# A change to a kernel

A Trainium2 kernel in raw Bass. Each change is traced through the code before it is run; then its result is given, and at the end why.

## The inputs

From the reference program:

~~~python
D_MODEL = 2048
BATCH = 1
SEQ = 256
DEPTH = 2
N_A_LAYERS = DEPTH // 2
N_B_LAYERS = DEPTH - N_A_LAYERS
EXPAND = 2
D_INNER = EXPAND * D_MODEL
HG_KEY_DIM = 128
HG_HEADS = D_MODEL // HG_KEY_DIM
HG_KEY_TOTAL = HG_HEADS * HG_KEY_DIM
HG_VAL_DIM = D_INNER // HG_HEADS
HG_CHUNK = 64
MLA_HEADS = 32
Q_LORA = 768
KV_LORA = 512
NOPE_DIM = 128
ROPE_DIM = 64
V_DIM = 128
ATTN_BLOCK = 128
ROPE_THETA = 10000.0
EPS = 1e-6
kernel_name = "yoco_hgrn2_mla_hybrid"
_drawn_inputs = setup_inputs
def setup_inputs(seed: int = 0) -> dict:
    key = jax.random.key(seed)
    ks = jax.random.split(key, 20)
    def w(k, shape, fan_in):
        return jax.random.normal(k, shape, jnp.float32) * fan_in ** -0.5
    def gain(k, shape):
        return 1.0 + 0.02 * jax.random.normal(k, shape, jnp.float32)
    hg_in_cols = 2 * HG_KEY_TOTAL + 2 * D_INNER
    return {
        "x": jax.random.normal(ks[0], (BATCH, SEQ, D_MODEL), jnp.float32),
        "norm_g": gain(ks[1], (DEPTH, D_MODEL)),
        "hg_w_in": w(ks[2], (N_A_LAYERS, D_MODEL, hg_in_cols), D_MODEL),
        "hg_g_norm": gain(ks[3], (N_A_LAYERS, HG_VAL_DIM)),
        "hg_w_out": w(ks[4], (N_A_LAYERS, D_INNER, D_MODEL), D_INNER),
        "hg_lb": 0.5 * jax.random.normal(ks[5], (DEPTH, HG_KEY_TOTAL), jnp.float32),
        "kv_in_norm_g": gain(ks[6], (D_MODEL,)),
        "w_kv_down": w(ks[7], (D_MODEL, KV_LORA + ROPE_DIM), D_MODEL),
        "kv_norm_g": gain(ks[8], (KV_LORA,)),
        "w_kv_up": w(ks[9], (KV_LORA, MLA_HEADS * (NOPE_DIM + V_DIM)), KV_LORA),
        "mla_w_in": w(ks[10], (N_B_LAYERS, D_MODEL, Q_LORA + D_INNER), D_MODEL),
        "mla_q_norm_g": gain(ks[11], (N_B_LAYERS, Q_LORA)),
        "mla_w_q_up": w(ks[12], (N_B_LAYERS, Q_LORA, MLA_HEADS * (NOPE_DIM + ROPE_DIM)), Q_LORA),
        "mla_w_out": w(ks[13], (N_B_LAYERS, D_INNER, D_MODEL), D_INNER),
        "final_norm_g": gain(ks[14], (D_MODEL,)),
    }
def setup_inputs(seed=0):
    import zlib
    import numpy as np
    out = dict(_drawn_inputs(seed))
    spreads = {}
    factors = {'hg_g_norm': 5.983,
     'kv_in_norm_g': 8.0,
     'kv_norm_g': 8.0,
     'mla_q_norm_g': 8.0,
     'final_norm_g': 2.785}
    for name, (base, spread) in spreads.items():
        noise = np.random.default_rng([zlib.crc32(name.encode()), seed]).standard_normal(out[name].shape)
        drawn = base * np.exp(spread * noise) if base else spread * noise
        out[name] = __import__('jax').numpy.asarray(drawn.astype(out[name].dtype))
    for name, factor in factors.items():
        out[name] = (out[name] * factor).astype(out[name].dtype)
    return out
~~~

## The kernel

This version passes the check below. Parts that the changes do not touch are left out, as marked.

~~~python
import concourse.bass as bass
from concourse import mybir
from contextlib import ExitStack
TOKENS = 256
TILES = TOKENS // 128
D_MODEL = 2048
D_INNER = 4096
KEY_DIM = 128
HG_HEADS = 16
HG_VAL = 256
MLA_HEADS = 32
Q_LORA = 768
KV_LORA = 512
NOPE = 128
ROPE = 64
V_DIM = 128
# ... lines 17 to 20 left out
KT = D_MODEL // 128
KT_INNER = D_INNER // 128
KT_Q = Q_LORA // 128
KT_C = KV_LORA // 128
UNIT = 1024
UNIT_Q = 1152
RING = 4
AHEAD = 3
STEPS = 8
A_UNITS = 24
# ... lines 31 to 43 stand in the diff
SCORES_AT = (16, 17, 18, 19)
OUT_AT = 21
CONST_COLS = 128 + 128 + 256 + 256 + 384
LEVEL_COLS = 64
# ... lines 48 to 54 stand in the diff
    ACT = mybir.ActivationFunctionType
    AX = mybir.AxisListType
    ds = bass.ds
    ctx = ExitStack()
    with ctx:
        def sb(name, shape, dt=fp32, stack=ctx):
            return stack.enter_context(nc.sbuf_tensor(name, shape, dt))
        def sem(name):
            return ctx.enter_context(nc.semaphore(name))
# ... lines 64 to 74 left out
        cos_sb = const_sb[:, 256:512]
        sin_sb = const_sb[:, 512:768]
        causal = const_sb[:, 768:1152]
        g_hg = gain_sb[:, 0:KT]
        g_mla = gain_sb[:, KT:2 * KT]
        g_kvin = gain_sb[:, 2 * KT:3 * KT]
        g_c = gain_sb[:, 3 * KT:3 * KT + KT_C]
        g_q = gain_sb[:, 3 * KT + KT_C:3 * KT + KT_C + KT_Q]
        at = 3 * KT + KT_C + KT_Q
        g_o = gain_sb[:, at:at + 2]
        lb_in = gain_sb[:, at + 2:at + 2 + 2 * HG_HEADS]
        sums = sb("sums", [128, 16])
        rnorm = sb("rnorm", [128, 8])
        ms = sb("ms", [128, 8])
        r_x = sb("r_x", [128, TILES])
        r_h = sb("r_h", [128, TILES])
# ... lines 91 to 116 left out
        cqT_hi = sb("cqT_hi", [128, KT_Q, TOKENS], f32r, stack=b_mem)
        cqT_lo = sb("cqT_lo", [128, KT_Q, TOKENS], f32r, stack=b_mem)
# ... lines 119 to 121 left out
        rot_sb = sb("rot_sb", [128, 2, TOKENS], stack=b_mem)
        k_even = sb("k_even", [128, TOKENS], stack=b_mem)
        k_odd = sb("k_odd", [128, TOKENS], stack=b_mem)
# ... lines 125 to 133 left out
        cq_nat = [v_sb[:, :, :].rearrange("p t n -> p (t n)")[:, 0:Q_LORA],
                  gate_b[:, :, :].rearrange("p t n -> p (t n)")[:, 0:Q_LORA]]
        f_mem = ExitStack()
        h_fin = sb("h_fin", [128, TILES, D_MODEL], stack=f_mem)
        final_sb = sb("final_sb", [128, D_MODEL], stack=f_mem)
        f_mem.close()
        ps = ctx.enter_context(nc.psum_tensor("ps", [128, 8 * 512], fp32))
        def bank(b, n=1):
            return ps[:, b * 512:(b + n) * 512]
# ... lines 143 to 148 left out
        h_stored = sem("h_stored")
        h_back = [sem(f"h_back{g}") for g in range(GROUPS)]
        gain_back = sem("gain_back")
        out_stored = sem("out_stored")
        hi_ready = sem("hi_ready")
        lo_ready = sem("lo_ready")
        unit_done = sem("unit_done")
# ... lines 156 to 160 left out
        factor_ready = sem("factor_ready")
# ... lines 162 to 193 left out
        y_lo = sem("y_lo")
        stream_turned = sem("stream_turned")
        stream_hi = sem("stream_hi")
        stream_lo = sem("stream_lo")
# ... lines 198 to 204 stand in the diff
        c_scaled = sem("c_scaled")
        c_turned = sem("c_turned")
        c_hi = sem("c_hi")
        c_lo = sem("c_lo")
        kr_raw = sem("kr_raw")
        kr_rot = sem("kr_rot")
        kr_step = sem("kr_step")
        cq_sum = sem("cq_sum")
# ... lines 213 to 236 left out
        def slot(base, n):
            return (base + n) % RING
        def known(v):
            return isinstance(v, int)
        def lo_part(dve, dst, src, gain, high):
            return dve.scalar_tensor_tensor(out=dst, in0=src, scalar=gain, in1=high.bitcast(fp32),
                                            op0=ALU.mult, op1=ALU.subtract)
        def b_cols(n):
            return UNIT_Q if 4 <= n % B_UNITS < 8 else UNIT
        def halves(ap, level):
            m = 1 << level
# ... lines 248 to 263 stand in the diff
                return None
            width = UNIT // rows
            return [(gain[:, kt + e:kt + e + 1], slice(e * width, (e + 1) * width)) for e in range(rows)]
        def unit_number(base, i, per, n):
# ... lines 268 to 271 left out
        def _(sp):
            x_rows = x.rearrange("(t p) n -> p t n", p=128)
            def load_x(g, done):
                sp.dma_start(h[:, :, g * 512:(g + 1) * 512], x_rows[:, :, g * 512:(g + 1) * 512]).then_inc(done, 16)
            def load(unit, s, src, cols):
                if not known(unit) or unit >= RING:
# ... lines 278 to 286 stand in the diff
            for n in range(RING, 2 * RING):
                load(n, n - RING, w_a[n], UNIT)
            sp.dma_start(const_sb[:, 128:], consts[:, 128:]).then_inc(const_ready, 16)
            sp.dma_start(mask_sb[:, :], masks).then_inc(const_ready, 16)
            with sp.Fori(2, STEPS * A_UNITS // RING) as i:
                for n in range(RING):
                    load(i * RING + n, n, w_a[i * RING + n], UNIT)
# ... lines 294 to 312 stand in the diff
                    load(j * B_UNITS + (B0 + n), slot(B0, n), src, b_cols(n))
# ... lines 314 to 320 stand in the diff
                    sp.dma_start(h_fin[:, :, cols], h_store.rearrange("(t p) n -> p t n", p=128)[:, :, cols]).then_inc(h_back[i - 2], 16)
                if i == 2 + GROUPS:
# ... lines 323 to 334 stand in the diff
            pool.wait_ge(half_ready, 1)
            def rsqrt(dst, n, done):
                pool.tensor_tensor(dst[:, 0:n], ms[:, 0:n], minus_half[:, 0:n], ALU.pow).then_inc(done, 1)
            pool.wait_ge(mean_done, 1)
            rsqrt(r_x, TILES, norm_ready)
            def a_step(j):
                pool.memset(behind[:, :], 0.0).then_inc(behind_clear, 1)
                pool.wait_ge(behind_clear, j + 1)
                for level in range(LEVELS - 1):
# ... lines 344 to 347 left out
                    shape = [128, PAIR // (2 * m), m]
                    pool.tensor_tensor(to_first, to_first, f_second[:, :, m - 1:m].to_broadcast(shape),
                                       ALU.add).then_inc(behind_added, 1)
                    pool.wait_ge(behind_added, j * (LEVELS - 1) + (level + 1))
                    pool.tensor_tensor(f_second, f_second, f_first[:, :, m - 1:m].to_broadcast(shape),
                                       ALU.add).then_inc(range_ready, 1)
# ... lines 354 to 361 left out
            pool.wait_ge(c_ms, 2)
            pool.wait_ge(y_ready, STEPS)
            rsqrt(rnorm, TILES, c_norm)
            pool.wait_ge(c_ms, 4)
            pool.wait_ge(c_scaled, TILES)
# ... lines 367 to 370 left out
        def _(act):
            def split_hi(base, i, per, n, cols=UNIT):
                s = slot(base, n)
                turn = (base + n - s) // RING + 1
                act.wait_ge(raw_ready[s], i * (per // RING * 16) + 16 * turn)
                if not known(i) or base + i * per + n >= RING:
                    act.wait_ge(unit_done, i * per + (base + n - RING + 1))
                for gain, at in unit_gains(unit_number(base, i, per, n)) or [(1.0, slice(0, cols))]:
                    last = act.activation(w_hi[:, s, at], w_raw[:, s, at], ACT.Copy, scale=gain)
                last.then_inc(hi_ready, 1)
            def mean(n, src, width, done):
                act.activation(ms[:, 0:n], src, ACT.Copy, scale=1.0 / width, bias=EPS).then_inc(done, 1)
            def c_mean(src, square, done):
                for t in range(TILES):
                    act.activation(ms[:, t:t + 1], src[:, t:t + 1], ACT.Copy, scale=r_h2[:, square, t:t + 1],
                                   bias=EPS).then_inc(done, 1)
            def x_hi(pair):
                act.wait_ge(turned, pair + 1)
                for e in range(2):
                    kt = 2 * pair + e
                    act.activation(nT_hi[:, kt, :], bank(x_bank(pair))[:, e * TOKENS:(e + 1) * TOKENS], ACT.Copy,
                                   scale=g_hg[:, kt:kt + 1]).then_inc(n_hi, 1)
            def x_squares(g):
                act.wait_ge(x_ready[g], 16)
                for t in range(TILES):
                    if g >= 2:
# ... lines 397 to 405 stand in the diff
            def y_out(jp):
                def gate_sigmoid():
                    act.wait_ge(unit_done, jp * A_UNITS + A_UNITS)
                    for t in range(TILES):
                        last = act.activation(gate[:, t, :], bank(4 + t), ACT.Sigmoid, scale=r_x[:, t:t + 1])
# ... lines 411 to 418 left out
            def a_step(j, first):
                if not first:
                    gate_sigmoid, turned_hi = y_out(j - 1)
                for n in range(A_UNITS):
# ... lines 423 to 458 left out
                    if n == 17:
                        act.wait_ge(unit_done, j * A_UNITS + 16)
# ... lines 461 to 475 left out
            def h_squares(g, stream, done):
                for t in range(TILES):
                    act.wait_ge(h_ready, TILES * (done - 1) + t + 1)
                    act.activation(bank(6 + t), stream[:, t, g * 512:(g + 1) * 512], ACT.Square,
                                   accum_out=sums[:, 8 + 4 * t + g:9 + 4 * t + g]).then_inc(h_sq, 1)
# ... lines 481 to 485 left out
            for g in range(GROUPS):
                for n in range(O_UNITS):
                    split_hi(WO0, g, O_UNITS, n + AHEAD)
                    if g == 0 and n == 0:
                        gate_sigmoid()
                    if g == 0 and n == 2:
                        turned_hi()
                    if g and n == 1:
# ... lines 494 to 500 stand in the diff
                if n == 1:
                    turned_stream_hi(GROUPS - 1)
                if n == 2:
                    act.wait_ge(h_sum, 2)
                    mean(TILES, h_sums[:, :], D_MODEL, mean_done)
                if n == 7:
                    act.wait_ge(unit_done, KV0 + 8)
                    act.wait_ge(stream_lo, GROUPS)
                    for t in range(TILES):
                        act.activation(bank(5 + t), bank(t), ACT.Square, accum_out=sums[:, t:t + 1]).then_inc(c_sq, 1)
                    act.wait_ge(c_sq, 2)
                    act.wait_ge(square_ready, 3)
# ... lines 513 to 530 stand in the diff
                    for t in range(TILES):
                        last = act.activation(gate_b[:, t, :], bank(2 + t), ACT.Sigmoid, scale=r_h[:, t:t + 1])
                    last.then_inc(gbsig_ready, 1)
                def turned_hi():
                    act.wait_ge(ybturn_done, jp + 1)
                    act.activation(aT_hi[:, ds(jp * 4, 4), :].rearrange("p c t -> p (c t)"), bank(6, 2), ACT.Copy).then_inc(yb_hi, 1)
                return gate_sigmoid, turned_hi
            def b_step(j, first):
                if not first:
                    gate_sigmoid, turned_hi = yb_out(j - 1)
                for n in range(B_UNITS):
                    split_hi(B0, j, B_UNITS, n + AHEAD, b_cols(n + AHEAD))
                    if n == 0 and not first:
                        gate_sigmoid()
                    if n == 1:
                        act.wait_ge(unit_done, j * B_UNITS + (B0 + 2))
                        act.activation(k_nope[:, :, :].rearrange("p h t -> p (h t)"), bank(0, 2), ACT.Copy).then_inc(kn_ready, 1)
# ... lines 548 to 554 stand in the diff
                    if n == 7:
                        act.wait_ge(unit_done, j * B_UNITS + (B0 + 8))
                        act.activation(q_rope[:, :, :].rearrange("p h t -> p (h t)"), bank(0), ACT.Copy).then_inc(qr_raw, 1)
                    if n in (12, 14):
# ... lines 559 to 562 left out
                    if n in (10, 12):
                        pair = (10, 12).index(n)
                        act.wait_ge(neg_ready, j * 2 + (pair + 1))
                        for i in range(2):
                            for t in range(TILES):
                                cols = prob[:, i, 128 * t:128 + 256 * t]
                                last = act.activation(cols, cols, ACT.Exp, scale=ATT_SCALE, bias=row_max[:, pair, t, i:i + 1],
                                                      accum_out=row_sum[:, pair, 2 * i + t:2 * i + t + 1])
# ... lines 571 to 589 left out
        def _(dve):
            def split_lo(base, i, per, n, cols=UNIT):
                s = slot(base, n)
                dve.wait_ge(hi_ready, i * per + (base + n + 1))
                gains = unit_gains(unit_number(base, i, per, n))
                if gains is None:
                    last = dve.tensor_tensor(w_lo[:, s, 0:cols], w_raw[:, s, 0:cols], w_hi[:, s, 0:cols].bitcast(fp32),
                                             ALU.subtract)
                for gain, at in gains or []:
                    last = lo_part(dve, w_lo[:, s, at], w_raw[:, s, at], gain, w_hi[:, s, at])
                last.then_inc(lo_ready, 1)
# ... lines 601 to 612 left out
            def lower_bounds():
                dve.wait_ge(lb_exp, 1)
                dve.tensor_tensor(lb_tmp[:, 2, :], lb_tmp[:, 0, :], lb_tmp[:, 1, :], ALU.add).then_inc(lb_step, 1)
# ... lines 616 to 618 left out
                dve.tensor_tensor(lb[:, :], lb_tmp[:, 0, :], lb_tmp[:, 2, :], ALU.mult).then_inc(lb_step, 1)
                dve.wait_ge(lb_step, 6)
                dve.tensor_scalar(one_lb[:, :], lb[:, :], -1.0, 1.0, ALU.mult, ALU.add).then_inc(lb_step, 1)
# ... lines 622 to 626 left out
            def take_factor(b, norm):
                dve.wait_ge(factor_done, norm)
                dve.tensor_copy(row_factor[:, :], bank(b)[:, 0:TOKENS]).then_inc(factor_ready, 1)
                dve.wait_ge(factor_ready, norm)
            def by_factor(dst, src, heads):
                return dve.tensor_tensor(dst.rearrange("p (i t) -> p i t", i=heads), src.rearrange("p (i t) -> p i t", i=heads),
                                         row_factor[:, None, :].to_broadcast([128, heads, TOKENS]), ALU.mult)
            def stream_sum(squares_done, squares, done):
                dve.wait_ge(squares_done, squares)
# ... lines 636 to 644 stand in the diff
            def y_out(jp):
                def gated():
                    dve.wait_ge(gsig_ready, jp + 1)
                    for t in range(TILES):
                        last = dve.scalar_tensor_tensor(out=gate[:, t, :], in0=bank(4 + t), scalar=r_x[:, t:t + 1],
# ... lines 650 to 653 left out
                    for t in range(TILES):
                        for e in range(2):
                            cols = gate[:, t, e * HG_VAL:(e + 1) * HG_VAL]
# ... lines 657 to 668 left out
            def a_step(j, first):
                def decayed(level):
# ... lines 671 to 675 left out
                    dve.tensor_tensor(second_half, second_half, halves(qT[:, :], level)[1], ALU.mult).then_inc(qk_ready, 1)
                def take_scores(blk):
# ... lines 678 to 682 left out
                    for level in range(LEVELS - 1):
                        dve.wait_ge(att_step, j * (4 * (LEVELS - 1)) + (blk * (LEVELS - 1) + level + 1))
                        at = 128 + level * LEVEL_COLS
# ... lines 686 to 693 left out
                for n in range(A_UNITS):
# ... lines 695 to 709 left out
                    if n == 7:
# ... lines 711 to 713 left out
                        by_factor(logf[:, :], bank(1), 2).then_inc(f_ready, 1)
                        by_factor(qT[:, :], bank(0), 2).then_inc(q_ready, 1)
# ... lines 716 to 730 left out
            def residual(g, stream, loaded, banks, done):
                dve.wait_ge(loaded, 16)
                dve.wait_ge(unit_done, done)
                for t in range(TILES):
                    cols = stream[:, t, g * 512:(g + 1) * 512]
                    dve.tensor_tensor(cols, bank(banks + t), cols, ALU.add).then_inc(h_ready, 1)
# ... lines 737 to 742 left out
            for g in range(GROUPS):
                for n in range(O_UNITS):
                    split_lo(WO0, g, O_UNITS, n + AHEAD)
                    if g == 0 and n == 0:
                        gated()
                    if g == 0 and n == 2:
                        turned_lo()
                    if g and n == 0:
# ... lines 751 to 757 stand in the diff
                if n == 1:
                    turned_stream_lo(GROUPS - 1)
                    stream_sum(h_sq, TILES * GROUPS, 2)
                if n == 3:
                    factor_diagonal(r_h, 2)
                    dve.tensor_tensor(r_h2[:, 0, :], r_h[:, :], r_h[:, :], ALU.mult).then_inc(square_ready, 1)
                    dve.wait_ge(square_ready, 1)
                    for i, width in ((1, KV_LORA), (2, Q_LORA)):
                        dve.tensor_scalar(r_h2[:, i, :], r_h2[:, 0, :], 1.0 / width, None, ALU.mult).then_inc(square_ready, 1)
                if n == 5:
                    take_factor(7, 2)
                if n == 7:
                    dve.wait_ge(c_norm, 1)
                    for t in range(TILES):
                        dve.tensor_scalar(c_nat[:, t, :], bank(t), rnorm[:, t:t + 1], r_h[:, t:t + 1],
# ... lines 773 to 800 stand in the diff
                    for t in range(TILES):
                        last = dve.scalar_tensor_tensor(out=gate_b[:, t, :], in0=bank(2 + t), scalar=r_h[:, t:t + 1],
                                                        in1=gate_b[:, t, :], op0=ALU.mult, op1=ALU.mult)
                    last.then_inc(bsilu_ready, 1)
# ... lines 805 to 807 left out
                    for pair in range(2):
                        for i in range(2):
                            for t in range(TILES):
                                m = 2 * pair + i
                                cols = gate_b[:, t, m * V_DIM:(m + 1) * V_DIM]
                                at = (4 + pair) * 512 + (2 * i + t) * V_DIM
# ... lines 814 to 823 left out
            def b_step(j, first):
                def row_maxima(pair):
# ... lines 826 to 828 left out
                    dve.tensor_tensor(prob[:, :, :], bank(4 + 2 * pair, 2).rearrange("p (i n) -> p i n", i=2)[:, :, 0:384],
                                      causal[:, None, :].to_broadcast([128, 2, 384]), ALU.add).then_inc(score_masked, 1)
# ... lines 831 to 835 left out
                    dve.tensor_scalar(row_max[:, pair, :, :], row_max[:, pair, :, :], -ATT_SCALE, None,
                                      ALU.mult).then_inc(neg_ready, 1)
                if not first:
                    gated, turned_lo = yb_out(j - 1)
                for n in range(B_UNITS):
                    split_lo(B0, j, B_UNITS, n + AHEAD, b_cols(n + AHEAD))
                    if n == 0 and not first:
                        gated()
# ... lines 844 to 851 stand in the diff
                        dve.wait_ge(unit_done, j * B_UNITS + (B0 + 4))
                        dve.tensor_copy(v_sb[:, :, :].rearrange("p t n -> p (t n)"), bank(2, 2)).then_inc(v_ready, 1)
                    if n == 7:
                        dve.wait_ge(unit_done, j * B_UNITS + (B0 + 8))
                        dve.tensor_copy(q_nope[:, :, :].rearrange("p h t -> p (h t)"), bank(4, 2)).then_inc(qn_ready, 1)
                    if n == 8:
                        dve.wait_ge(qr_rot, j + 1)
                        dve.tensor_tensor(rot_sb[:, :, :], bank(1).rearrange("p (i t) -> p i t", i=2),
                                          sin_sb[:, None, :].to_broadcast([128, 2, TOKENS]), ALU.mult).then_inc(qr_step, 1)
                        dve.tensor_tensor(q_rope[:, :, :], q_rope[:, :, :],
                                          cos_sb[:, None, :].to_broadcast([128, 2, TOKENS]), ALU.mult).then_inc(qr_step, 1)
                        dve.wait_ge(qr_step, j * 3 + 2)
                        dve.tensor_tensor(q_rope[:, :, :], q_rope[:, :, :], rot_sb[:, :, :], ALU.add).then_inc(qr_step, 1)
# ... lines 865 to 873 left out
            for g in range(GROUPS):
                for n in range(O_UNITS):
# ... lines 876 to 880 left out
                        turned_lo()
                    if g and n == 0:
                        residual(g - 1, h_fin, h_back[g - 1], 2 * ((g - 1) % 2), OUT0 + g * O_UNITS)
            residual(GROUPS - 1, h_fin, h_back[GROUPS - 1], 2 * ((GROUPS - 1) % 2), UNITS)
# ... lines 885 to 895 stand in the diff
            def natural(base, i, per, n, xT, kts, cols, banks, first, last):
                s = slot(base, n)
                pe.wait_ge(lo_ready, i * per + (base + n + 1))
                for e, kt in enumerate(kts):
                    w = slice(e * cols, (e + 1) * cols)
# ... lines 901 to 907 left out
                return mm.then_inc(unit_done, 1)
            def turned_out(base, i, per, n, xT, parts):
                s = slot(base, n)
                pe.wait_ge(lo_ready, i * per + (base + n + 1))
                for place, kt, at, first, last in parts:
                    w = slice(place * 128, (place + 1) * 128)
                    acc = ps[:, at:at + TOKENS]
                    pe.matmul(acc, w_hi[:, s, w], xT[0][:, kt, :], start=first, stop=False, skip_group_check=True)
                    pe.matmul(acc, w_hi[:, s, w], xT[1][:, kt, :], start=False, stop=False, skip_group_check=True)
                    mm = pe.matmul(acc, w_lo[:, s, w], xT[0][:, kt, :], start=False, stop=last, skip_group_check=True)
                return mm.then_inc(unit_done, 1)
            nT = (nT_hi, nT_lo)
# ... lines 920 to 922 left out
            def turn_x(pair):
# ... lines 924 to 926 left out
                for e in range(2):
                    for t in range(TILES):
                        at = x_bank(pair) * 512 + e * TOKENS + t * 128
# ... lines 930 to 932 left out
            def turn_stream(g):
# ... lines 934 to 936 left out
                for c in range(4):
                    for t in range(TILES):
                        at = 4 * 512 + c * TOKENS + t * 128
# ... lines 940 to 947 left out
            def turn_y(src, first_bank, done):
                for c in range(4):
                    for t in range(TILES):
                        at = first_bank * 512 + c * TOKENS + t * 128
                        mm = pe.transpose(ps[:, at:at + 128], src[:, t, c * 128:(c + 1) * 128], ident)
                mm.then_inc(done, 1)
            def a_step(j, first):
                def scores(blk):
# ... lines 956 to 966 left out
                    for level in range(LEVELS - 1):
                        at = base + 128 + level * LEVEL_COLS
# ... lines 969 to 1018 left out
            def project(base, h_before, y_count, extra, turn):
                for g in range(GROUPS):
                    for n in range(O_UNITS):
# ... lines 1022 to 1025 left out
                        if g >= 2 and n == 0:
                            pe.wait_ge(h_ready, TILES * (h_before + g - 1))
# ... lines 1028 to 1039 left out
                if g == 0:
                    pe.wait_ge(y_ready, STEPS)
                    turn_y(gate, 4, yturn_done)
                else:
                    turn_stream(g - 1)
# ... lines 1045 to 1067 stand in the diff
                    factor_rows(7, 2)
                if n == 11:
                    pe.wait_ge(c_scaled, 2)
                    for kt in range(KT_C):
                        for t in range(TILES):
# ... lines 1073 to 1080 stand in the diff
                        m = 2 * pair + i
                        key = (k_even, k_odd)[i]
                        for t in range(TILES):
                            q = slice(t * 128, (t + 1) * 128)
                            keys = slice(0, (t + 1) * 128)
                            at = (4 + 2 * pair + i) * 512 + 128 * t
# ... lines 1087 to 1090 left out
                def turn_probs(pair):
                    pe.wait_ge(p_ready, j * 2 + (pair + 1))
                    for i in range(2):
                        for c in range(3):
                            at = (4 + 2 * pair + i) * 512 + c * 128
                            mm = pe.transpose(ps[:, at:at + 128], prob[:, i, c * 128:(c + 1) * 128], ident)
                    mm.then_inc(pturn_done, 1)
                def weigh_values(pair):
                    pe.wait_ge(pT_ready, j * 2 + (pair + 1))
                    for i in range(2):
                        v = slice((2 * pair + i) * V_DIM, (2 * pair + i + 1) * V_DIM)
                        at = (4 + pair) * 512 + i * 256
# ... lines 1103 to 1106 left out
                for n in range(B_UNITS):
# ... lines 1108 to 1113 left out
                    elif n < 4:
                        if n == 2:
                            if first:
                                pe.wait_ge(c_scaled, 6)
# ... lines 1118 to 1120 left out
                    elif n < 8:
# ... lines 1122 to 1128 left out
                        for place in range(9):
                            kt, m = divmod((n - 4) * 9 + place, 6)
                            at = (4 * 512 + m * TOKENS) if m < 4 else (m - 4) * TOKENS
                            parts.append((place, kt, at, kt == 0 and m % 2 == 0, kt == KT_Q - 1))
                        turned_out(B0, j, B_UNITS, n, cqT, parts)
                    else:
                        if n == 8:
                            pe.wait_ge(v_ready, j + 1)
                        u = n - 8
                        natural(B0, j, B_UNITS, n, nT, (2 * u, 2 * u + 1), 512, (2, 3), u == 0, u == 7)
                    if n == 0 and first:
# ... lines 1140 to 1148 stand in the diff
                    if n == 8:
                        pe.wait_ge(qr_raw, j + 1)
                        rotated(bank(1), q_rope[:, :, :].rearrange("p i t -> p (i t)")).then_inc(qr_rot, 1)
                    if n == 10:
                        pe.wait_ge(qn_ready, j + 1)
                        pe.wait_ge(qr_step, j * 3 + 3)
                        if first:
                            pe.wait_ge(kr_step, 6)
# ... lines 1157 to 1179 left out
def score_masks():
    import numpy as np
    s, t = np.arange(128)[:, None], np.arange(128)[None, :]
    masks = [s == t]
# ... lines 1184 to 1186 left out
    return np.ascontiguousarray(np.concatenate(masks, axis=1).astype(np.float32))
# ... lines 1188 to 1201 left out
    return np.ascontiguousarray(np.concatenate([p.astype(np.float32) for p in parts], axis=1))
def units(w, rows_per_unit, cols):
    import numpy as np
    k, n = w.shape
    a = w.reshape(k // (128 * rows_per_unit), rows_per_unit, 128, n // cols, cols)
    return np.ascontiguousarray(a.transpose(3, 0, 2, 1, 4)).reshape(n // cols, -1, 128, rows_per_unit * cols)
def by_column(v):
    return v.reshape(-1, 128).T
def kernel(x, norm_g, hg_w_in, hg_g_norm, hg_w_out, hg_lb, kv_in_norm_g, w_kv_down, kv_norm_g,
# ... lines 1211 to 1215 left out
    a = {k: np.asarray(v) for k, v in dict(
        x=x, norm_g=norm_g, w_in=hg_w_in, g_norm=hg_g_norm, w_o=hg_w_out, lb=hg_lb, kvin=kv_in_norm_g,
        kv=w_kv_down, kvn=kv_norm_g, up=w_kv_up, mw=mla_w_in, qn=mla_q_norm_g, qup=mla_w_q_up,
        mo=mla_w_out, fin=final_norm_g).items()}
    w_in = a["w_in"][0]
    key = HG_HEADS * KEY_DIM
    q, f = (w_in[:, i * key:(i + 1) * key].reshape(D_MODEL, STEPS, 256) for i in range(2))
    qf = np.concatenate([q, f], axis=2).reshape(D_MODEL, STEPS * 512)
    parts = [qf, w_in[:, 2 * key:2 * key + D_INNER], w_in[:, 2 * key + D_INNER:]]
# ... lines 1225 to 1235 stand in the diff
    qup = a["qup"][0].reshape(Q_LORA, STEPS, 4, NOPE + ROPE)
    qcols = np.concatenate([qup[..., :NOPE].reshape(Q_LORA, STEPS, -1), qup[..., NOPE:].reshape(Q_LORA, STEPS, -1)], axis=2)
    w_bq = qcols.reshape(KT_Q, 128, STEPS, 6, 128).transpose(2, 0, 3, 1, 4).reshape(STEPS, 4, 9, 128, 128)
    w_bq = np.ascontiguousarray(w_bq.transpose(0, 1, 3, 2, 4)).reshape(-1, 128, UNIT_Q)
    w_bg = units(mw[:, Q_LORA:], 2, 512).reshape(-1, 128, UNIT)
    w_out = units(a["mo"][0], 2, 512).reshape(-1, 128, UNIT)
# ... lines 1242 to 1248 stand in the diff
    nc = bacc.Bacc("TRN2", target_bir_lowering=False, num_devices=1)
    args = {k: nc.dram_tensor(k, v.shape, mybir.dt.from_np(v.dtype), kind="ExternalInput").ap()
            for k, v in arrays.items()}
    args["out"] = nc.dram_tensor("out", (1, TOKENS, D_MODEL), mybir.dt.float32, kind="ExternalOutput").ap()
    args["h_store"] = nc.dram_tensor("h_store", (TOKENS, D_MODEL), mybir.dt.float32, kind="Internal").ap()
# ... lines 1254 to 1256 left out
~~~

## The check

Each version is built for the chip and then run in the instruction-level simulator with its race detector on. The run must end, and the outputs must be finite and agree with the reference within bounds. A version can fail by a data race, a semaphore race, a deadlock, NaN or inf, wrong values, a read of memory that it has not written, or a refusal by the build. The simulator fills memory that was never written with NaN and refuses most reads of bytes that still belong to an earlier tile.

## Change 1, to the kernel above

~~~diff
--- before.py
+++ after.py
@@ -31,13 +31,14 @@
 B_UNITS = 16
 GROUPS = D_MODEL // 512
 O_UNITS = KT_INNER // 2
-C_UNITS = 10
+KV_UNITS = 8
 CQ_UNITS = 12
+ROPE_UNITS = 2
+C_UNITS = KV_UNITS + CQ_UNITS + ROPE_UNITS
 A0 = 0
 WO0 = A0 + STEPS * A_UNITS
 KV0 = WO0 + GROUPS * O_UNITS
-CQ0 = KV0 + C_UNITS
-B0 = CQ0 + CQ_UNITS
+B0 = KV0 + C_UNITS
 OUT0 = B0 + STEPS * B_UNITS
 UNITS = OUT0 + GROUPS * O_UNITS
 LEVELS = 8
@@ -48,7 +49,7 @@
 MASK_COLS = (LEVELS - 1) * LEVEL_COLS + 128
 PAIR = 2 * TOKENS
 GAIN_COLS = 3 * KT + KT_C + KT_Q + 2 + 2 * HG_HEADS
-def build(nc, w_a, w_o, w_kv, w_cq, w_bkv, w_bq, w_bg, w_out, x, consts, masks, gains, final_g, out, h_store):
+def build(nc, w_a, w_o, w_c, w_bkv, w_bq, w_bg, w_out, x, consts, masks, gains, final_g, out, h_store):
     fp32 = mybir.dt.float32
     f32r = mybir.dt.float32r
     ALU = mybir.AluOpType
@@ -198,7 +199,6 @@
         h_ready = sem("h_ready")
         h_sq = sem("h_sq")
         h_sum = sem("h_sum")
-        fin_gained = sem("fin_gained")
         c_sq = sem("c_sq")
         c_ms = sem("c_ms")
         c_norm = sem("c_norm")
@@ -248,16 +248,15 @@
             v = ap.rearrange("p (b i m) -> p b i m", i=2, m=m)
             return v[:, :, 0, :], v[:, :, 1, :]
         def unit_gains(unit):
-            if KV0 <= unit < CQ0:
-                n, gain, rows = unit - KV0, g_kvin, 2
-                kt = 2 * n
-                if n >= 8:
-                    rows, kt = 8, 8 * (n - 8)
-            elif CQ0 <= unit < B0:
-                n, gain, rows = unit - CQ0, g_mla, 2
-                kt = 2 * n
-                if n >= 8:
-                    rows, kt = 4, 4 * (n - 8)
+            n = unit - KV0
+            if 0 <= n < KV_UNITS:
+                gain, rows, kt = g_kvin, 2, 2 * n
+            elif KV_UNITS <= n < KV_UNITS + 8:
+                gain, rows, kt = g_mla, 2, 2 * (n - KV_UNITS)
+            elif KV_UNITS + 8 <= n < KV_UNITS + CQ_UNITS:
+                gain, rows, kt = g_mla, 4, 4 * (n - KV_UNITS - 8)
+            elif KV_UNITS + CQ_UNITS <= n < C_UNITS:
+                gain, rows, kt = g_kvin, 8, 8 * (n - KV_UNITS - CQ_UNITS)
             elif B0 <= unit < OUT0 and (unit - B0) % B_UNITS >= 8:
                 gain, rows, kt = g_mla, 2, 2 * ((unit - B0) % B_UNITS - 8)
             else:
@@ -278,9 +277,9 @@
                     sp.wait_ge(lo_ready, unit - (RING - 1))
                 sp.dma_start(w_raw[:, s, 0:cols], src).then_inc(raw_ready[s], 16)
             sp.dma_start(ident, consts[:, 0:128]).then_inc(ident_ready, 16)
+            load(0, 0, w_a[0], UNIT)
             load_x(0, x_ready[0])
             sp.dma_start(gain_sb[:, :], gains).then_inc(gain_ready, 16)
-            load(0, 0, w_a[0], UNIT)
             for n in range(1, GROUPS):
                 load_x(n, x_ready[n])
                 load(n, n, w_a[n], UNIT)
@@ -294,19 +293,21 @@
             for n in range(RING):
                 load(WO0 + n, slot(WO0, n), w_o[n], UNIT)
             sp.wait_ge(score_done, 4 * STEPS)
+            def store_stream(g):
+                sp.wait_ge(h_ready, TILES * (g + 1))
+                cols = slice(g * 512, (g + 1) * 512)
+                sp.dma_start(h_store.rearrange("(t p) n -> p t n", p=128)[:, :, cols], h[:, :, cols]).then_inc(h_stored, 16)
             for i in range(1, GROUPS * O_UNITS // RING):
+                if i >= 6 and (i - 6) % 4 == 0:
+                    store_stream((i - 6) // 4)
                 if i <= GROUPS:
                     load_x(i - 1, x_again[i - 1])
                 for n in range(RING):
                     load(WO0 + i * RING + n, n, w_o[i * RING + n], UNIT)
-            for n in range(RING):
-                load(KV0 + n, slot(KV0, n), w_kv[n], UNIT)
-            sp.wait_ge(h_ready, TILES * GROUPS)
-            sp.dma_start(h_store.rearrange("(t p) n -> p t n", p=128), h[:, :, :]).then_inc(h_stored, 16)
-            for n in range(RING, C_UNITS):
-                load(KV0 + n, slot(KV0, n), w_kv[n], UNIT)
-            for n in range(CQ_UNITS):
-                load(CQ0 + n, slot(CQ0, n), w_cq[n], UNIT)
+            for n in range(C_UNITS):
+                load(KV0 + n, slot(KV0, n), w_c[n], UNIT)
+                if n == RING:
+                    store_stream(GROUPS - 1)
             with sp.Fori(0, STEPS) as j:
                 for n in range(B_UNITS):
                     src = w_bkv[j * 4 + n] if n < 4 else w_bq[j * 4 + (n - 4)] if n < 8 else w_bg[j * 8 + (n - 8)]
@@ -314,7 +315,7 @@
             for n in range(2 * RING):
                 load(OUT0 + n, slot(OUT0, n), w_out[n], UNIT)
             sp.wait_ge(yb_lo, STEPS)
-            sp.wait_ge(h_stored, 16)
+            sp.wait_ge(h_stored, 16 * GROUPS)
             for i in range(2, GROUPS * O_UNITS // RING):
                 if i < 2 + GROUPS:
                     cols = slice((i - 2) * 512, (i - 1) * 512)
@@ -323,12 +324,12 @@
                     sp.dma_start(final_sb[:, :], final_g.partition_broadcast(128)).then_inc(gain_back, 16)
                 for n in range(RING):
                     load(OUT0 + i * RING + n, slot(OUT0, n), w_out[i * RING + n], UNIT)
-            for part in range(4):
-                tile, half = divmod(part, 2)
+            for part in range(TILES * GROUPS):
+                tile, g = divmod(part, GROUPS)
+                cols = slice(g * 512, (g + 1) * 512)
                 sp.wait_ge(fin_scaled, part + 1)
-                sp.dma_start(out[0, tile * 128:(tile + 1) * 128, half * 1024:(half + 1) * 1024],
-                             h_fin[:, tile, half * 1024:(half + 1) * 1024]).then_inc(out_stored, 16)
-            sp.wait_ge(out_stored, 4 * 16)
+                sp.dma_start(out[0, tile * 128:(tile + 1) * 128, cols], h_fin[:, tile, cols]).then_inc(out_stored, 16)
+            sp.wait_ge(out_stored, TILES * GROUPS * 16)
         @block.gpsimd
         def _(pool):
             pool.memset(minus_half[:, :], -0.5).then_inc(half_ready, 1)
@@ -397,9 +398,9 @@
                         act.wait_ge(sq_done, TILES * g + t - 3)
                     act.activation(att[:, TILES * (g % 2) + t, 0:512], h[:, t, g * 512:(g + 1) * 512], ACT.Square,
                                    accum_out=sums[:, 8 + 4 * t + g:9 + 4 * t + g]).then_inc(sq_done, 1)
+            split_hi(A0, 0, A_UNITS, 0)
             act.wait_ge(gain_ready, 16)
             x_hi(0)
-            split_hi(A0, 0, A_UNITS, 0)
             x_hi(1)
             for n in range(1, AHEAD):
                 split_hi(A0, 0, A_UNITS, n)
@@ -494,7 +495,7 @@
                         h_squares(g - 1, h, g)
                     if g and n == 3:
                         turned_stream_hi(g - 1)
-            for n in range(C_UNITS + CQ_UNITS):
+            for n in range(C_UNITS):
                 split_hi(KV0, 0, 0, n + AHEAD)
                 if n == 0:
                     h_squares(GROUPS - 1, h, GROUPS)
@@ -513,18 +514,19 @@
                     c_mean(sums[:, 0:TILES], 1, c_ms)
                 if n == 11:
                     act.wait_ge(c_turned, 1)
-                    act.wait_ge(h_stored, 16)
+                    act.wait_ge(h_stored, 16 * GROUPS)
                     for kt in range(KT_C):
                         act.activation(cT_hi[:, kt, :], ps[:, kt * TOKENS:(kt + 1) * TOKENS], ACT.Copy,
                                        scale=g_c[:, kt:kt + 1]).then_inc(c_hi, 1)
-            act.wait_ge(unit_done, B0)
-            for t in range(TILES):
-                act.wait_ge(kr_step, 6)
-                act.wait_ge(c_sq, 2 + 2 * t)
-                act.activation(bank(7), bank(3 + t), ACT.Square, accum_out=sums[:, 2 + 2 * t:3 + 2 * t]).then_inc(c_sq, 1)
-                act.activation(bank(2)[:, 0:256], bank(5 + t)[:, 0:256], ACT.Square, accum_out=sums[:, 3 + 2 * t:4 + 2 * t]).then_inc(c_sq, 1)
-            act.wait_ge(cq_sum, 1)
-            c_mean(sums[:, 6:8], 2, c_ms)
+                if n == KV_UNITS + CQ_UNITS - 1:
+                    act.wait_ge(unit_done, KV0 + KV_UNITS + CQ_UNITS)
+                    for t in range(TILES):
+                        for i, src in enumerate((bank(3 + t), bank(5 + t)[:, 0:256])):
+                            act.wait_ge(c_sq, 2 + 2 * t + i)
+                            act.activation(bank(2)[:, 0:src.shape[1]], src, ACT.Square,
+                                           accum_out=sums[:, 2 + 2 * t + i:3 + 2 * t + i]).then_inc(c_sq, 1)
+                    act.wait_ge(cq_sum, 1)
+                    c_mean(sums[:, 6:8], 2, c_ms)
             def yb_out(jp):
                 def gate_sigmoid():
                     act.wait_ge(unit_done, jp * B_UNITS + (B0 + B_UNITS))
@@ -548,7 +550,7 @@
                         if first:
                             act.wait_ge(c_turned, 2)
                             for kt in range(KT_Q):
-                                act.activation(cqT_hi[:, kt, :], ps[:, 5 * 512 + kt * TOKENS:5 * 512 + (kt + 1) * TOKENS],
+                                act.activation(cqT_hi[:, kt, :], ps[:, 4 * 512 + kt * TOKENS:4 * 512 + (kt + 1) * TOKENS],
                                                ACT.Copy, scale=g_q[:, kt:kt + 1]).then_inc(c_hi, 1)
                     if n == 2 and not first:
                         turned_hi()
@@ -636,9 +638,9 @@
                 dve.tensor_reduce(h_sums[:, :], sums[:, 8:16].rearrange("p (t g) -> p t g", t=TILES), AX.X,
                                   ALU.add).then_inc(h_sum, 1)
             dve.memset(ones[:, :], 1.0)
+            split_lo(A0, 0, A_UNITS, 0)
             dve.wait_ge(gain_ready, 16)
             x_lo(0)
-            split_lo(A0, 0, A_UNITS, 0)
             x_lo(1)
             for n in range(1, AHEAD):
                 split_lo(A0, 0, A_UNITS, n)
@@ -751,7 +753,7 @@
                         residual(g - 1, h, x_again[g - 1], 2 * ((g - 1) % 2), WO0 + g * O_UNITS)
                     if g and n == 3:
                         turned_stream_lo(g - 1)
-            for n in range(C_UNITS + CQ_UNITS):
+            for n in range(C_UNITS):
                 split_lo(KV0, 0, 0, n + AHEAD)
                 if n == 0:
                     residual(GROUPS - 1, h, x_again[GROUPS - 1], 2 * ((GROUPS - 1) % 2), KV0)
@@ -773,28 +775,23 @@
                                           ALU.mult, ALU.mult).then_inc(c_scaled, 1)
                     dve.memset(k_even[:, :], 0.0).then_inc(kr_step, 1)
                     dve.memset(k_odd[:, :], 0.0).then_inc(kr_step, 1)
-                if n == 9:
-                    dve.wait_ge(unit_done, KV0 + C_UNITS)
-                    by_factor(rot_sb[:, 0, :], bank(2)[:, 0:TOKENS], 1).then_inc(kr_raw, 1)
+                if n == KV_UNITS + CQ_UNITS - 1:
+                    dve.wait_ge(c_sq, 6)
+                    dve.tensor_reduce(sums[:, 6:8], sums[:, 2:6].rearrange("p (t g) -> p t g", t=TILES), AX.X,
+                                      ALU.add).then_inc(cq_sum, 1)
+                    dve.wait_ge(c_norm, 2)
+                    for t in range(TILES):
+                        for cols, src in ((slice(0, 512), bank(3 + t)), (slice(512, Q_LORA), bank(5 + t)[:, 0:256])):
+                            dve.tensor_scalar(cq_nat[t][:, cols], src, rnorm[:, t:t + 1], r_h[:, t:t + 1],
+                                              ALU.mult, ALU.mult).then_inc(c_scaled, 1)
+                if n == C_UNITS - 1:
+                    dve.wait_ge(unit_done, B0)
+                    by_factor(rot_sb[:, 0, :], bank(7)[:, 0:TOKENS], 1).then_inc(kr_raw, 1)
                 if n == 11:
                     for kt in range(KT_C):
                         dve.wait_ge(c_hi, kt // 2 * 2 + 2)
                         lo_part(dve, cT_lo[:, kt, :], ps[:, kt * TOKENS:(kt + 1) * TOKENS], g_c[:, kt:kt + 1],
                                 cT_hi[:, kt, :]).then_inc(c_lo, 1)
-                    dve.wait_ge(kr_rot, 1)
-                    dve.tensor_tensor(rot_sb[:, 1, :], bank(2)[:, 256:512], sin_sb, ALU.mult).then_inc(kr_step, 1)
-                    dve.tensor_tensor(rot_sb[:, 0, :], rot_sb[:, 0, :], cos_sb, ALU.mult).then_inc(kr_step, 1)
-                    dve.wait_ge(kr_step, 4)
-                    dve.tensor_tensor(k_even[0:64, :], rot_sb[0:64, 0, :], rot_sb[0:64, 1, :], ALU.add).then_inc(kr_step, 1)
-                    dve.tensor_tensor(k_odd[64:128, :], rot_sb[64:128, 0, :], rot_sb[64:128, 1, :], ALU.add).then_inc(kr_step, 1)
-            dve.wait_ge(c_sq, 6)
-            dve.tensor_reduce(sums[:, 6:8], sums[:, 2:6].rearrange("p (t g) -> p t g", t=TILES), AX.X,
-                              ALU.add).then_inc(cq_sum, 1)
-            dve.wait_ge(c_norm, 2)
-            for t in range(TILES):
-                for cols, src in ((slice(0, 512), bank(3 + t)), (slice(512, Q_LORA), bank(5 + t)[:, 0:256])):
-                    dve.tensor_scalar(cq_nat[t][:, cols], src, rnorm[:, t:t + 1], r_h[:, t:t + 1],
-                                      ALU.mult, ALU.mult).then_inc(c_scaled, 1)
             def yb_out(jp):
                 def gated():
                     dve.wait_ge(gbsig_ready, jp + 1)
@@ -844,8 +841,14 @@
                     if n == 1 and first:
                         for kt in range(KT_Q):
                             dve.wait_ge(c_hi, KT_C + KT_Q)
-                            lo_part(dve, cqT_lo[:, kt, :], ps[:, 5 * 512 + kt * TOKENS:5 * 512 + (kt + 1) * TOKENS],
+                            lo_part(dve, cqT_lo[:, kt, :], ps[:, 4 * 512 + kt * TOKENS:4 * 512 + (kt + 1) * TOKENS],
                                     g_q[:, kt:kt + 1], cqT_hi[:, kt, :]).then_inc(c_lo, 1)
+                            dve.wait_ge(kr_rot, 1)
+                            dve.tensor_tensor(rot_sb[:, 1, :], bank(7)[:, 256:512], sin_sb, ALU.mult).then_inc(kr_step, 1)
+                            dve.tensor_tensor(rot_sb[:, 0, :], rot_sb[:, 0, :], cos_sb, ALU.mult).then_inc(kr_step, 1)
+                            dve.wait_ge(kr_step, 4)
+                            dve.tensor_tensor(k_even[0:64, :], rot_sb[0:64, 0, :], rot_sb[0:64, 1, :], ALU.add).then_inc(kr_step, 1)
+                            dve.tensor_tensor(k_odd[64:128, :], rot_sb[64:128, 0, :], rot_sb[64:128, 1, :], ALU.add).then_inc(kr_step, 1)
                     if n == 2 and not first:
                         turned_lo()
                     if n == 3:
@@ -885,11 +888,11 @@
             stream_sum(h_sq, 2 * TILES * GROUPS, 3)
             dve.wait_ge(fin_norm, 1)
             dve.wait_ge(gain_back, 16)
-            for part in range(4):
-                t, half = divmod(part, 2)
-                cols = h_fin[:, t, half * 1024:(half + 1) * 1024]
+            for part in range(TILES * GROUPS):
+                t, g = divmod(part, GROUPS)
+                cols = h_fin[:, t, g * 512:(g + 1) * 512]
                 dve.scalar_tensor_tensor(out=cols, in0=cols, scalar=rnorm[:, t:t + 1],
-                                         in1=final_sb[:, half * 1024:(half + 1) * 1024],
+                                         in1=final_sb[:, g * 512:(g + 1) * 512],
                                          op0=ALU.mult, op1=ALU.mult).then_inc(fin_scaled, 1)
         @block.tensor
         def _(pe):
@@ -1045,23 +1048,26 @@
             project(WO0, 0, y_lo, wo_banks, wo_turn)
             def rotated(dst, src):
                 return pe.matmul(dst, rotate, src, start=True, stop=True)
-            for n in range(C_UNITS + CQ_UNITS):
+            for n in range(C_UNITS):
                 if n < 8:
                     if n == 0:
                         pe.wait_ge(h_ready, TILES * 3)
                     pe.wait_ge(stream_lo, n // 2 + 1)
                     natural(KV0, 0, 0, n, nT, (2 * n, 2 * n + 1), 512, (0, 1), n == 0, n == 7)
-                elif n < C_UNITS:
-                    turned_out(KV0, 0, 0, n, nT, [(e, 8 * (n - 8) + e, 2 * 512, n == 8 and e == 0, n == 9 and e == 7)
-                                                  for e in range(8)])
-                elif n < C_UNITS + 8:
-                    u = n - C_UNITS
+                elif n < KV_UNITS + 8:
+                    u = n - KV_UNITS
                     natural(KV0, 0, 0, n, nT, (2 * u, 2 * u + 1), 512, (3, 4), u == 0, u == 7)
-                else:
-                    u = n - C_UNITS - 8
+                elif n < KV_UNITS + CQ_UNITS:
+                    u = n - KV_UNITS - 8
                     if u == 0:
                         pe.wait_ge(c_sq, 2)
                     natural(KV0, 0, 0, n, nT, range(4 * u, 4 * u + 4), 256, (5, 6), u == 0, u == 3)
+                else:
+                    u = n - KV_UNITS - CQ_UNITS
+                    if u == 0:
+                        pe.wait_ge(factor_ready, 2)
+                    turned_out(KV0, 0, 0, n, nT, [(e, 8 * u + e, 7 * 512, u == 0 and e == 0, u == 1 and e == 7)
+                                                  for e in range(8)])
                 if n == 1:
                     turn_stream(GROUPS - 1)
                 if n == 5:
@@ -1073,8 +1079,6 @@
                             at = kt * TOKENS + t * 128
                             mm = pe.transpose(ps[:, at:at + 128], c_nat[:, t, kt * 128:(kt + 1) * 128], ident)
                     mm.then_inc(c_turned, 1)
-                    pe.wait_ge(kr_raw, 1)
-                    rotated(bank(2)[:, 256:512], rot_sb[:, 0, :]).then_inc(kr_rot, 1)
             def b_step(j, first):
                 def head_scores(pair):
                     for i in range(2):
@@ -1140,9 +1144,11 @@
                         pe.wait_ge(c_scaled, 6)
                         for kt in range(KT_Q):
                             for t in range(TILES):
-                                at = 5 * 512 + kt * TOKENS + t * 128
+                                at = 4 * 512 + kt * TOKENS + t * 128
                                 mm = pe.transpose(ps[:, at:at + 128], cq_nat[t][:, kt * 128:(kt + 1) * 128], ident)
                         mm.then_inc(c_turned, 1)
+                        pe.wait_ge(kr_raw, 1)
+                        rotated(bank(7)[:, 256:512], rot_sb[:, 0, :]).then_inc(kr_rot, 1)
                     if n == 2 and not first:
                         pe.wait_ge(yb_ready, j)
                         turn_y(gate_b, 6, ybturn_done)
@@ -1225,11 +1231,9 @@
     w_a = np.stack([units(p, 2, 512) for p in parts], axis=1).reshape(STEPS * A_UNITS, 128, UNIT)
     w_o = units(a["w_o"][0], 2, 512).reshape(-1, 128, UNIT)
     rope2 = np.concatenate([a["kv"][:, KV_LORA:]] * 2, axis=1)
-    w_kv = np.concatenate([units(a["kv"][:, :KV_LORA], 2, 512).reshape(-1, 128, UNIT),
-                           units(rope2, 8, 128).reshape(-1, 128, UNIT)])
     mw = a["mw"][0]
-    w_cq = np.concatenate([units(mw[:, :512], 2, 512).reshape(-1, 128, UNIT),
-                           units(mw[:, 512:Q_LORA], 4, 256).reshape(-1, 128, UNIT)])
+    w_c = np.concatenate([units(w, rows, cols).reshape(-1, 128, UNIT) for w, rows, cols in (
+        (a["kv"][:, :KV_LORA], 2, 512), (mw[:, :512], 2, 512), (mw[:, 512:Q_LORA], 4, 256), (rope2, 8, 128))])
     up = a["up"].reshape(KV_LORA, STEPS, 4, 2, 128)
     w_bkv = np.stack([units(up[:, :, :, i].reshape(KV_LORA, -1), 2, 512) for i in range(2)],
                      axis=1).reshape(-1, 128, UNIT)
@@ -1242,7 +1246,7 @@
     gains = np.ascontiguousarray(np.concatenate(
         [by_column(v) for v in (a["norm_g"][0], a["norm_g"][1], a["kvin"], a["kvn"], a["qn"][0], a["g_norm"][0],
                                 a["lb"][0], a["lb"][1])], axis=1))
-    arrays = dict(w_a=w_a, w_o=w_o, w_kv=w_kv, w_cq=w_cq, w_bkv=w_bkv, w_bq=w_bq, w_bg=w_bg, w_out=w_out,
+    arrays = dict(w_a=w_a, w_o=w_o, w_c=w_c, w_bkv=w_bkv, w_bq=w_bq, w_bg=w_bg, w_out=w_out,
                   x=a["x"][0], consts=constants(), masks=score_masks(), gains=gains,
                   final_g=a["fin"].reshape(1, -1))
     arrays = {k: np.ascontiguousarray(v) for k, v in arrays.items()}
~~~

### Trace

1. Hunks in order.
 - Constants: `C_UNITS` becomes 8+12+2 = 22, the old 10+12. `CQ0` goes, and `B0 = KV0 + 22` is unchanged.
 - `build` takes one `w_c`; `fin_gained` is dropped.
 - `unit_gains`: new ranges 0-7, 8-15, 16-19, 20-21 over KV0.
 - sync: weight unit 0 is loaded before x and the gains; `store_stream(g)` makes four stores on `h_stored`; one KV loop; wait of 64; eight output parts.
 - scalar: the first split moves before the gain wait; `h_stored` wait of 64; the query-latent squares move to n == 19 with scratch `bank(2)`; cqT is read from bank 4 on.
 - vector: the first split moves; sum and scaling of the query latent at n == 19; `kr_raw` at n == 21 from bank 7; the key rotation moves to `b_step` n == 1; eight final parts.
 - tensor: rope units run last, into bank 7; cqT transposes go to bank 4 on; `rotated` goes to bank 7 in `b_step` n == 0.
 - host: `w_c` is concatenated from four pieces.

2. Do weights, gains and units agree? `w_c` holds kv (2048/256 = 8 units), mw[:, :512] (8), mw[:, 512:768] (2048/512 = 4) and rope2 (2048/1024 = 2), in that order. The gains are g_kvin rows 2, g_mla rows 2, g_mla rows 4, g_kvin rows 8, with kt starting at 0 in each piece. PE branches at 8, 16 and 20 with the same kt ranges. These match. A-phase units give negative n and fall to the `return None` branch, so the early split of unit 0 needs no gains.

3. Can the stores of h stall or race? For i = 6 the wait is `h_ready` 2. The loads issued so far reach w_o unit 23, and the residual of group 0 needs units up to 15 done. For i = 10 and 14 the values are 4 and 6, with 39 and 55 loaded against 31 and 47 needed. The last store comes after KV unit 4 is loaded and needs `h_ready` 8, which DVE raises at n == 0. Each store reads columns already finished. Every `h_stored` consumer asks for 64, the full sum of four DMAs, so partial engine increments cannot meet it. The Trainium skill's caution about shared DMA semaphores is respected. The final store waits for all 8*16.

4. Does the n == 19 block hang? ACT has split up to unit 22, and DVE runs `split_lo` of 22 before its own block, so PE can finish unit 19 and raise `unit_done` to KV0+20. ACT brings `c_sq` from 2 to 6, waiting 2, 3, 4, 5 before the writes, so the repeated writes of bank 2 are ordered. DVE waits 6, reduces, and raises `cq_sum`. ACT makes `c_ms` 3 and 4, pool answers with `c_norm` 2, and DVE scales into v_sb and gate_b, bringing `c_scaled` to 6. ACT passed `h_stored` 64 at n == 11, which DVE inherits through `c_sq`. No cycle appears.

5. Are bank 2 and bank 7 free? Bank 2 was last read by the group 3 residual at n == 0, long before. Its next PE write is in B, after the `c_scaled` 6 wait. For bank 7, ACT's h squares used it at n == 0, then `factor_rows(7, 2)` wrote it. PE waits `factor_ready` 2 before unit 20, which is raised by the copy out of that bank in `take_factor`. PE units 20 and 21 write bank 7 while ACT and DVE read banks 3-6, which are different banks. This closes.

6. Transposes of the query latent: 4*512 + 6*256 = 3584 words from the start, so banks 4, 5 and 6. Bank 4 holds latent t = 1 columns and banks 5 and 6 the last 256 columns of each tile. DVE reads them all before `c_scaled` reaches 6, and PE waits for 6. ACT and DVE later read at the same base. Bank 7 stays for the key.

7. Key chain. DVE at n == 21 waits `unit_done` B0, writes `rot_sb[:, 0, :]` and raises `kr_raw` 1. PE in the first B step waits for it and writes `bank(7)[:, 256:512]`, raising `kr_rot` 1. DVE waits `kr_rot` 1 in b_step n == 1. PE issues that matmul without needing anything from DVE's n == 1, so there is no deadlock.

8. How often does the rotation run? The added lines are indented at the depth of `dve.wait_ge(c_hi, KT_C + KT_Q)`, inside `for kt in range(KT_Q):`. Is that really the loop body? `lo_part(...)` stands at that same column and the added `dve.wait_ge(kr_rot, 1)` does too, so it is. The block runs for kt = 0..5.

9. Trip kt = 0: `kr_step` is 2 from the memsets. The sin product makes it 3, the cos product 4, `dve.wait_ge(kr_step, 4)` orders the sums behind both, and the sums make it 5 and 6. This is the intended result.

10. Trip kt = 1: `kr_rot` is still 1 and the wait passes. The sin product rewrites `rot_sb[:, 1, :]` while nothing waited for the sums of kt = 0 that read it. The cos product rewrites `rot_sb[:, 0, :]` in place. Then `dve.wait_ge(kr_step, 4)` is satisfied by the value 6 reached in the first trip, or by the 4 even earlier, so it covers none of this trip's writes (counts 7 and 8). The sum into `k_even[0:64, :]` then reads `rot_sb[0:64, 0, :]` written by the instruction directly before it, with no semaphore between. The Trainium skill's VectorE page says the DRAIN does not make a same-engine read after write safe; the tail of a tile just written was measured stale. Elsewhere this kernel puts a wait between such pairs, as in `dve.wait_ge(qr_step, j * 3 + 2)`. Nothing orders this pair, so it is a race on rot_sb.

11. Middle and last trips: kt = 3 begins at `kr_step` 14+4 by the same count, 2+4*4 = 18 after kt = 3, and after kt = 5 it is 26. Correction: kt = 3 begins at 2+4*3 = 14 and ends at 18. Each trip repeats the unordered pair. The values are wrong as well: rot_sb[:, 0, :] ends as raw·cos^6, so k_even and k_odd hold raw·cos^6 + rotated·sin, which changes every rotated key score where cos differs from 1.

12. Does PE see it differently? `pe.wait_ge(kr_step, 6)` at n == 10 is met after kt = 0, but PE's later `lo_ready` waits put the remaining trips before it. No further fault is needed.

13. The final scaling uses `divmod(part, 4)` on both DVE and sync, with 512 columns each, and `fin_scaled` part+1 matches. This holds.

14. Weighing: the rotation inside the kt loop gives, from its second trip, a DVE read of rot_sb directly after its DVE write with only a stale wait, on every schedule. It is met before any output is compared. Wrong keys follow and rank second, visible only at the end. The forecast is a data race on `rot_sb` at kt = 1.

Verdict before the run: it fails with a data race (chance of passing: 3 in 100).

### Result

The version failed with a data race.

~~~text
RaceCondition: Single-core race (core 0)
WRITE(rot_sb) without proper synchronization with prior op READ(rot_sb) which is DVE instruction #910, but this WRITE is only synchronized with DVE instructions through #909.
Prior Instruction I-2805 : DVE TensorTensor wait:S[kr_step]>=4 out=[dt.float32@k_even_set:[[256, 64], [1, 256]]] in=[dt.float32@rot_sb_set:[[512, 64], [1, 256]], dt.float32@rot_sb_set+256:[[512, 64], [1, 256]]] op=AluOpType.add  update:S[kr_step]++1
Current Instruction I-2810 : DVE TensorTensor wait:S[kr_rot]>=1 out=[dt.float32@rot_sb_set+256:[[512, 128], [1, 256]]] in=[dt.float32@ps_set+3840:[[4096, 128], [1, 256]], dt.float32@const_sb_set+512:[[1152, 128], [1, 256]]] op=AluOpType.mult  update:S[kr_step]++1
~~~

## Trying a fix

Step 10 found this fault. `I-2805` is the `k_even` sum of trip kt = 0, DVE #910, reading `rot_sb`. `I-2810` is the sin product of trip kt = 1, synchronized only through #909. The rotation has to run once, after the `KT_Q` loop.

~~~diff
--- before.py
+++ after.py
@@ -844,10 +844,10 @@
                             lo_part(dve, cqT_lo[:, kt, :], ps[:, 4 * 512 + kt * TOKENS:4 * 512 + (kt + 1) * TOKENS],
                                     g_q[:, kt:kt + 1], cqT_hi[:, kt, :]).then_inc(c_lo, 1)
-                            dve.wait_ge(kr_rot, 1)
-                            dve.tensor_tensor(rot_sb[:, 1, :], bank(7)[:, 256:512], sin_sb, ALU.mult).then_inc(kr_step, 1)
-                            dve.tensor_tensor(rot_sb[:, 0, :], rot_sb[:, 0, :], cos_sb, ALU.mult).then_inc(kr_step, 1)
-                            dve.wait_ge(kr_step, 4)
-                            dve.tensor_tensor(k_even[0:64, :], rot_sb[0:64, 0, :], rot_sb[0:64, 1, :], ALU.add).then_inc(kr_step, 1)
-                            dve.tensor_tensor(k_odd[64:128, :], rot_sb[64:128, 0, :], rot_sb[64:128, 1, :], ALU.add).then_inc(kr_step, 1)
+                        dve.wait_ge(kr_rot, 1)
+                        dve.tensor_tensor(rot_sb[:, 1, :], bank(7)[:, 256:512], sin_sb, ALU.mult).then_inc(kr_step, 1)
+                        dve.tensor_tensor(rot_sb[:, 0, :], rot_sb[:, 0, :], cos_sb, ALU.mult).then_inc(kr_step, 1)
+                        dve.wait_ge(kr_step, 4)
+                        dve.tensor_tensor(k_even[0:64, :], rot_sb[0:64, 0, :], rot_sb[0:64, 1, :], ALU.add).then_inc(kr_step, 1)
+                        dve.tensor_tensor(k_odd[64:128, :], rot_sb[64:128, 0, :], rot_sb[64:128, 1, :], ALU.add).then_inc(kr_step, 1)
                     if n == 2 and not first:
                         turned_lo()
~~~

Out of the loop, the rotation runs once: `kr_step` goes from 2 to 6, the wait for 4 covers both products, and PE's wait for 6 at n == 10 covers the sums and the reads of bank 7. The keys get one factor of cos. The patch adds no wait and no allocation. The remaining risk is a fault that the race hid, such as q units writing banks 4 and 5 before a left-out wait on `c_lo`; the earlier layout likely has that wait. Chance of passing: 90 in 100.

The patched version passed the check.

The pass bears out the cause: run once, the rotation cures the fault, with no added wait and nothing of the change given up. The run tests the whole version, so it proves no single hunk alone; the patched version was not run on a chip. The forecast's wait on `c_lo` before the q units is a guess at left-out lines, which the pass does not show. The printed code shows no second place to mend.

## Why change 1 failed

A wait for at least a count orders a trip's instructions only if the count cannot be reached before they finish. `dve.wait_ge(kr_rot, 1)` and `dve.wait_ge(kr_step, 4)` are absolute, so they fit a block that runs once. Before the change the block stood outside `for kt in range(KT_C):`, which protected it.

A chip would be harmed: by the code, the in-place cos product runs six times, leaving raw·cos^6 in `rot_sb[:, 0, :]`. From kt = 1 the stale wait also leaves the adds unordered after the products, which the Trainium skill's VectorE page calls unsafe. Whether the reported write-after-read pair alone would corrupt is left open. The chip case is not run.

The trace in hindsight. Steps 8 and 10 decided it: the loop body, and the sin product rewriting `rot_sb[:, 1, :]` "while nothing waited for the sums of kt = 0".

Step 14 forecasts the race on `rot_sb` at kt = 1 rightly, but rests it on "a DVE read of rot_sb directly after its DVE write". The message names another pair, a write of trip kt = 1 after a read of trip kt = 0, which step 10 also found and which comes earlier.

Step 11 is false at "kt = 3 begins at `kr_step` 14+4"; it begins at 14 and ends at 18, as the step then corrects. The final 26 is right.

The wrong values of step 11 follow from the code but no run shows them; the patched version lacks them, since the block runs once. Its pass also agrees with the closings of steps 2 to 7 and 13 in the simulator.

To carry over. When a block with in-place updates and absolute semaphore waits is moved next to a loop, check by indentation whether it lands in the loop body, and run the second trip: if the semaphore is not reset between the trips, a wait for a value reached in the first trip orders nothing in the second.
